# A change to a kernel

A Trainium2 kernel in raw Bass. Each change is traced through the code before it is run; then its result is given, and at the end why.

## The inputs

From the reference program:

~~~python
D_MODEL = 1024
BATCH = 1
SEQ = 1024
DEPTH = 1
HEAD_DIM = 64
N_Q_HEADS = 8
N_KV_HEADS = 2
ATTN_WIDTH = N_Q_HEADS * HEAD_DIM
KV_WIDTH = N_KV_HEADS * HEAD_DIM
CONV_WIDTH = D_MODEL - ATTN_WIDTH
MIX_WIDTH = ATTN_WIDTH + CONV_WIDTH
CONV_KERNEL = 31
WINDOW = 128
BLOCK = 128
ROPE_THETA = 10000.0
EPS = 1e-6
IN_WIDTH = ATTN_WIDTH + 2 * KV_WIDTH + ATTN_WIDTH + 2 * CONV_WIDTH + CONV_WIDTH
kernel_name = "hybrid_swa_sink_conformer_adaln"
_drawn_inputs = setup_inputs
def setup_inputs(seed: int = 0) -> dict:
    key = jax.random.key(seed)
    ks = jax.random.split(key, 16)
    f32 = jnp.float32
    n = lambda k, shape, s: jax.random.normal(k, shape, f32) * s
    return {
        "x": n(ks[0], (BATCH, SEQ, D_MODEL), 1.0),
        "c": n(ks[1], (BATCH, D_MODEL), 1.0),
        "w_ada": n(ks[2], (DEPTH, D_MODEL, 3 * D_MODEL), 0.5 * D_MODEL ** -0.5),
        "b_ada": n(ks[3], (DEPTH, 3 * D_MODEL), 0.02),
        "norm_w": 1.0 + n(ks[4], (DEPTH, D_MODEL), 0.02),
        "w_in": n(ks[5], (DEPTH, D_MODEL, IN_WIDTH), D_MODEL ** -0.5),
        "q_norm_w": 1.0 + n(ks[6], (DEPTH, HEAD_DIM), 0.02),
        "k_norm_w": 1.0 + n(ks[7], (DEPTH, HEAD_DIM), 0.02),
        "sinks": n(ks[8], (DEPTH, N_Q_HEADS), 0.5),
        "conv_w": n(ks[9], (DEPTH, CONV_KERNEL, CONV_WIDTH), CONV_KERNEL ** -0.5),
        "conv_b": n(ks[10], (DEPTH, CONV_WIDTH), 0.02),
        "ln_w": 1.0 + n(ks[11], (DEPTH, CONV_WIDTH), 0.02),
        "ln_b": n(ks[12], (DEPTH, CONV_WIDTH), 0.02),
        "w_out": n(ks[13], (DEPTH, MIX_WIDTH, D_MODEL), MIX_WIDTH ** -0.5),
    }
def setup_inputs(seed=0):
    import zlib
    import numpy as np
    out = dict(_drawn_inputs(seed))
    spreads = {}
    factors = {'b_ada': 7.04,
     'norm_w': 8.0,
     'q_norm_w': 8.0,
     'k_norm_w': 8.0,
     'sinks': 64.0,
     'conv_b': 26.486,
     'ln_w': 39.335,
     'ln_b': 40.595}
    for name, (base, spread) in spreads.items():
        noise = np.random.default_rng([zlib.crc32(name.encode()), seed]).standard_normal(out[name].shape)
        drawn = base * np.exp(spread * noise) if base else spread * noise
        out[name] = __import__('jax').numpy.asarray(drawn.astype(out[name].dtype))
    for name, factor in factors.items():
        out[name] = (out[name] * factor).astype(out[name].dtype)
    return out
~~~

## The kernel

This version passes the check below. Parts that the changes do not touch are left out, as marked.

~~~python
from contextlib import ExitStack
import numpy as np
import concourse.bass as bass
from concourse import mybir
F32 = mybir.dt.float32
F32R = mybir.dt.float32r
U8 = mybir.dt.uint8
ALU = mybir.AluOpType
ACT = mybir.ActivationFunctionType
AX = mybir.AxisListType
P = 128
D = 1024
S = 1024
HALF = 512
KT = D // P
NT = S // P
DH = 64
NH = 8
NKV = 2
GRP = NH // NKV
# ... lines 21 to 23 left out
NCT = 4
# ... lines 25 to 28 left out
def build(nc, x, c, w_ada, b_ada, norm_w, w_in, q_norm_w, k_norm_w, sinks,
          conv_w, conv_b, ln_w, ln_b, w_out, rope_rows, out):
    base = 16512
    def at(name, shape, dtype, offset):
        return nc.alloc_sbuf_tensor_at(name, [P] + shape, dtype, offset=base + offset)
    H_AT, W_AT, RAW_AT, XG_AT, C_AT, S_AT = 0, 65536, 131072, 143360, 176128, 201216
    Z_AT = W_AT
    h = at("h", [2, KT, S], F32R, H_AT)
    wts = at("wts", [4, 2, KT, U], F32R, W_AT)
    sel0 = at("sel0", [NH, P], F32, Z_AT)
    pcur = [at("pcur0", [GRP, P], F32, Z_AT + 4096), at("pcur1", [GRP, P], F32, XG_AT + 24576)]
    pprev = [at("pprev0", [GRP, P], F32, Z_AT + 6144), at("pprev1", [GRP, P], F32, XG_AT + 26624)]
# ... lines 41 to 46 stand in the diff
    cwrows = at("cwrows", [512], F32, Z_AT + 512)
    h32 = at("h32", [2, HALF], F32, Z_AT + 2560)
    junk = at("junk", [D], F32, Z_AT + 6656)
    ada_acc = at("ada_acc", [2, 2, 2, P], F32, Z_AT + 10752)
    vrows2 = at("vrows2", [P], F32, Z_AT + 14848)
    gacc = at("gacc", [D], F32, Z_AT + 10752)
    gdiag = at("gdiag", [NT, P], F32, Z_AT + 8192)
    raw = at("raw", [3, 1024], F32, RAW_AT)
    xs = at("xs", [NT, D], F32, XG_AT)
    att = at("att", [NCT, S], F32, XG_AT)
    gb = at("gb", [NCT, S], F32, XG_AT + 16384)
    sel1 = at("sel1", [NH, P], F32, XG_AT + 16384 + 12288)
    xr = at("xr", [NT, D], F32, XG_AT)
    z = at("z", [NCT, ZW], F32, C_AT)
    cacc = at("cacc", [2, S], F32, C_AT + 4 * 4 * ZW)
    slabs = [at("slab0", [KT, 2, 2 * P], F32, C_AT), at("slab1", [KT, 2, 2 * P], F32, W_AT + 49152)]
    lnbuf = at("lnbuf", [2, ZW], F32, C_AT + 2 * 4 * ZW)
    v = at("v", [5, P], F32, S_AT)
    qT = at("qT", [GRP, P], F32, S_AT + 2560)
    kT = at("kT", [2, P], F32, S_AT + 4608)
    ropr = at("ropr", [P], F32, S_AT + 5632)
    tab = at("tab", [2, 2, NKV, DH], F32, S_AT + 6144)
    gbc = at("gbc", [D], F32, S_AT)
    obuf = at("obuf", [2, HALF], F32, S_AT + 4096)
    spot = [S_AT + 8192]
    places = {}
    def small(name, shape, dtype=F32, over=None):
        if over:
            return at(name, shape, dtype, places[over])
        places[name] = spot[0]
        t = at(name, shape, dtype, spot[0])
# ... lines 78 to 80 left out
    ident = small("ident", [P])
# ... lines 82 to 86 left out
    wqk = small("wqk", [NKV, DH])
# ... lines 88 to 106 left out
    assert spot[0] <= 229344 - base, spot[0]
    C_C, C_NW, C_SH, C_SC, C_GT, C_CB, C_LW, C_LB = 0, 8, 16, 24, 32, 40, 44, 48
    with ExitStack() as ctx:
        def psum(name, shape):
            return ctx.enter_context(nc.psum_tensor(name, [P] + shape, F32))
        def sem(name):
            return ctx.enter_context(nc.semaphore(name))
        pm = psum("pm", [3, HALF])
        ps = psum("ps", [2, HALF])
        tr = psum("tr", [2, HALF])
        pv = psum("pv", [HALF])
        s_vec, s_cw, s_bc = sem("s_vec"), sem("s_cw"), sem("s_bc")
        s_x = [sem(f"s_x{t}") for t in range(NT)]
        s_slab = [[sem(f"s_slab{i}{e}") for e in range(2)] for i in range(2)]
        s_raw = [sem(f"s_raw{i}") for i in range(3)]
        s_rope = sem("s_rope")
        s_xr = [sem(f"s_xr{t}") for t in range(NT)]
        s_out = sem("s_out")
        g_const, g_rsx, g_tab = sem("g_const"), sem("g_rsx"), sem("g_tab")
        g_rs, g_mask = sem("g_rs"), sem("g_mask")
        g_blk0, g_link = sem("g_blk0"), sem("g_link")
        d_ylo, d_fin = sem("d_ylo"), sem("d_fin")
        d_sum, g_rstd, d_gp = sem("d_sum"), sem("g_rstd"), sem("d_gp")
        p_rows, p_xT, p_ada, p_main = sem("p_rows"), sem("p_xT"), sem("p_ada"), sem("p_main")
        p_gcol, p_gbc, p_T, p_S, p_PT, p_PV = sem("p_gcol"), sem("p_gbc"), sem("p_T"), sem("p_S"), sem("p_PT"), sem("p_PV")
        p_mean, p_var, p_bc, p_out = sem("p_mean"), sem("p_var"), sem("p_bc"), sem("p_out")
        d_wlo = sem("d_wlo")
# ... lines 134 to 140 stand in the diff
        d_glu, d_conv, d_gcol, d_ss, d_rope = sem("d_glu"), sem("d_conv"), sem("d_gcol"), sem("d_ss"), sem("d_rope")
        d_prod = sem("d_prod")
        d_cp, d_nmx, d_rden, d_gate, d_ya = sem("d_cp"), sem("d_nmx"), sem("d_rden"), sem("d_gate"), sem("d_ya")
        d_gdiag, d_sq, d_dm, d_var, d_ldiag, d_e, d_v, d_yb, d_o, d_link = (
            sem("d_gdiag"), sem("d_sq"), sem("d_dm"), sem("d_var"), sem("d_ldiag"), sem("d_e"), sem("d_v"),
            sem("d_yb"), sem("d_o"), sem("d_link"))
        units = [(w_in, A0), (w_in, G0), (w_in, G0 + U), (w_in, A0 + U), (w_in, Q0), (w_in, Q0 + U), (w_in, K0),
# ... lines 148 to 177 left out
        def wait_split(engine, u, p=1):
# ... lines 179 to 184 left out
        def piece_source(u, p, raw_like):
# ... lines 186 to 190 left out
            if src is w_out and p == 0:
                return [(raw_like[g * DH:(g + 1) * DH, :, :],
                         src[0, g * 256:(g + 1) * 256, c0:c0 + U].rearrange("(k p) n -> p k n", p=DH)) for g in range(NKV)]
            if transfers(u, p) == 4:
                out_ = []
                for j in range(2):
                    for g in range(NKV):
                        first = GA0 + (4 * g + 2 * ((c0 - GA0) // U) + j) * DH
                        out_.append((raw_like.rearrange("p k (j g d) -> p k j g d", j=2, g=NKV)[:, :, j, g, :],
                                     src[0, p * 512:(p + 1) * 512, first:first + DH].rearrange("(k p) d -> p k d", p=P)))
# ... lines 201 to 226 left out
        def y_src(k, sl):
            return att[:, k, sl] if k < NCT else gb[:, k - NCT, sl]
# ... lines 229 to 245 left out
        def _(sp):
# ... lines 247 to 283 left out
            sp.dma_start(wqk[:, 0, :], q_norm_w.to_broadcast([P, DH])).then_inc(s_bc, 16)
            sp.dma_start(wqk[:, 1, :], k_norm_w.to_broadcast([P, DH])).then_inc(s_bc, 16)
# ... lines 286 to 307 left out
            for i in range(2 * NT + 1):
                sp.wait_ge(d_fin, i + 1)
                t, sl = i % NT, slice(i // NT * HALF, (i // NT + 1) * HALF)
                if i >= 2 * NT - 1:
                    t, sl = NT - 1, slice(HALF + (i - 2 * NT + 1) * U, HALF + (i - 2 * NT + 2) * U)
# ... lines 313 to 315 left out
        def _(gp):
            linked = [0]
            def link(ins):
                linked[0] += 1
                ins.then_inc(g_link, 1)
                gp.wait_ge(g_link, linked[0])
            gp.memset(ones[:, :], 1.0).then_inc(g_const, 1)
            gp.memset(mhalf[:, :], -0.5).then_inc(g_const, 1)
            gp.wait_ge(g_const, 2)
            gp.affine_select(out=ident[:, :], in_=ones[:, :], compare_op=ALU.is_equal, fill=0.0,
                             base=0, pattern=[[-1, P]], channel_multiplier=1).then_inc(g_const, 1)
            link(gp.affine_select(out=junk[:, 0:P], in_=ones[:, :], compare_op=ALU.is_gt, fill=0.0,
                                  base=0, pattern=[[1, P]], channel_multiplier=-1))
            gp.tensor_copy(later[:, :], junk[:, 0:P]).then_inc(g_const, 1)
            def rms_x(t):
                gp.wait_ge(a_ssx, t + 1)
                link(gp.tensor_scalar(tiny[:, t:t + 1], ssx[:, t:t + 1], 1.0 / D, EPS, ALU.mult, ALU.add))
                gp.tensor_tensor(rsx[:, t:t + 1], tiny[:, t:t + 1], mhalf[:, t:t + 1], ALU.pow).then_inc(g_rsx, 1)
            def w_lo(i):
                u, p = pieces[i]
                gp.wait_ge(a_neg, ADDED.index(i) + 1)
                for to, src in piece_source(u, p, whalf(i, 1)):
                    gp.dma_start(to, src, accum_op=ALU.add).then_inc(g_add[ADDED.index(i)], 16)
# ... lines 339 to 342 left out
            gp.wait_ge(s_bc, 48)
            link(gp.tensor_scalar(wqk[:, 0, :], wqk[:, 0, :], DH ** -0.5, None, ALU.mult))
            link(gp.tensor_scalar(nsnk[:, :], snk[:, :], -1.0, None, ALU.mult))
            w_lo(8)
            w_lo(9)
            def tables(t):
                gp.wait_ge(s_rope, 16 * (t + 1))
                if t >= 2:
                    gp.wait_ge(d_rope, t - 1)
                cc = ropr[:, 0:DH].unsqueeze(1).to_broadcast([P, NKV, DH])
                gp.tensor_tensor(tab[:, t % 2, 0, :, :], cc, wqk[:, :, :], ALU.mult)
                for lo, other in ((0, 32), (32, 0)):
                    ss = ropr[:, DH + lo:DH + lo + 32].unsqueeze(1).to_broadcast([P, NKV, 32])
                    last = gp.tensor_tensor(tab[:, t % 2, 1, :, lo:lo + 32], ss, wqk[:, :, other:other + 32], ALU.mult)
                last.then_inc(g_tab, 1)
            def rms_qk(t):
                gp.wait_ge(d_ss, t + 1)
                if t >= 4:
                    gp.wait_ge(a_exp, t - 3)
                    gp.wait_ge(d_nmx, t - 3)
                link(gp.tensor_scalar(tiny[:, 0:10], ssq[:, :], 1.0 / DH, EPS, ALU.mult, ALU.add))
                gp.tensor_tensor(rsq[:, t % 4, :], tiny[:, 0:10], mhalf[:, :], ALU.pow).then_inc(g_rs, 1)
            def masks(b, g):
                gp.wait_ge(a_pt, 2 * b + g + 1)
                if b:
                    gp.affine_select(out=pprev[g][:, :, :], in_=pcur[g][:, :, :], compare_op=ALU.is_gt, fill=0.0,
# ... lines 369 to 376 stand in the diff
            for n in range(12):
                b2, b4, t = n - 2, n - 4, n - 1
                if 0 <= b4 < NT:
                    masks(b4, 0)
                    masks(b4, 1)
                if n == 9:
                    w_lo(17)
# ... lines 384 to 388 left out
                if b2 == 0:
                    gp.wait_ge(a_sel, 2)
                    gp.affine_select(out=sel0[:, :, :], in_=sel0[:, :, :], compare_op=ALU.is_ge, fill=FILL,
                                     base=0, pattern=[[0, NH], [-1, P]], channel_multiplier=1).then_inc(g_blk0, 1)
# ... lines 393 to 399 left out
            gp.wait_ge(d_var, 1)
            link(gp.tensor_scalar(tiny[:, 0:8], ssx[:, :], 1.0 / 512, EPS, ALU.mult, ALU.add))
            gp.tensor_tensor(rsx[:, :], tiny[:, 0:8], mhalf[:, 0:8], ALU.pow).then_inc(g_rstd, 1)
# ... lines 403 to 406 left out
        def _(pe):
            pe.wait_ge(g_const, 4)
            pe.wait_ge(s_vec, 48)
            pe.transpose(pv[:, 0:40], vrows[0:40, :], ident[0:40, 0:40]).then_inc(p_rows, 1)
            def x_transposes(idx):
# ... lines 412 to 416 left out
                for t in range(4):
                    last = pe.transpose(tr[:, k % 2, t * P:(t + 1) * P], xs[:, 4 * half + t, k * P:(k + 1) * P], ident[:, :])
                last.then_inc(p_xT, 1)
            def ada_bank(k):
                return pv if k % 2 == 0 else ps[:, 1, :]
# ... lines 422 to 424 left out
            def cw_rows():
                pe.wait_ge(s_cw, 80)
                pe.transpose(pv[:, 192:204], vrows2[0:12, :], ident[0:12, 0:12])
                for i in range(NCT):
                    last = pe.transpose(pv[:, 64 + 32 * i:64 + 32 * i + TAPS], cwrows[0:TAPS, i * P:(i + 1) * P],
                                        ident[0:TAPS, 0:TAPS])
# ... lines 431 to 447 left out
            def channel_step(out, slot, col, half, k):
                sl = slice(half * HALF, (half + 1) * HALF)
# ... lines 450 to 459 left out
            early = [(pm[:, 0, :], 1, 0), (pm[:, 1, :], 1, P), (pm[:, 2, :], 0, 0), (ps[:, 0, :], 0, P)]
            for k in range(KT):
                if 0 < k < KT - 1:
                    x_transposes(k + 1)
                    if k == 2:
                        pe.wait_ge(a_ab, 4)
                        keep_busy(ps[:, 1, 256:512], 4)
# ... lines 467 to 489 left out
            channel_tile(4, ps[:, 1, :], 2, 0, 0)
            channel_tile(5, pv[:, :], 2, P, 0, each=lambda k: x_transposes(KT + k - 1) if k >= 1 else None)
            pe.wait_ge(a_tanh, 1)
            channel_tile(6, pm[:, 0, :], 1, 0, 1, each=lambda k: x_transposes(KT + k + 7) if k < 1 else None)
            pe.wait_ge(a_tanh, 2)
            channel_tile(7, pm[:, 1, :], 0, 0, 1)
            pe.wait_ge(d_glu, 1)
            channel_tile(8, pm[:, 2, :], 1, P, 1)
            pe.wait_ge(d_glu, 2)
            channel_tile(9, ps[:, 0, :], 0, P, 1)
            def bank(i):
                return pm[:, (i - 10) % 3, :]
            def wait_bank(i):
                j = i - 3
                if j < 16:
                    sem_, value = {10: (a_tanh, 7), 11: (a_tanh, 8), 12: (d_glu, 5), 13: (d_glu, 6),
                                   14: (d_glu, 7), 15: (d_glu, 8)}[j]
# ... lines 507 to 511 left out
            pe.wait_ge(a_tanh, 5)
            channel_tile(10, bank(10), 2, 0, 1)
            pe.wait_ge(d_glu, 3)
            channel_tile(11, bank(11), 2, P, 1)
            wait_split(pe, 3)
            for i in range(12, 16):
                if i == 12:
                    pe.wait_ge(a_tanh, 6)
                else:
                    wait_bank(i)
                channel_tile(i, bank(i), 0, (i - 12) // 2 * P, i % 2)
            pe.wait_ge(d_gp, KT)
            pe.wait_ge(a_h32, 16)
            for i in range(KT):
                last = pe.matmul(tr[:, 0, i:i + 1], gacc[:, i * P:(i + 1) * P], ones[:, 0:1], start=True, stop=True)
            last.then_inc(p_gcol, 1)
            def transpose_qk(b):
                pe.wait_ge(d_rope, b + 1)
                if b == 0:
                    pe.wait_ge(d_gcol, 1)
                else:
                    pe.wait_ge(a_qT, b)
                if b >= 2:
                    pe.wait_ge(a_pt, 2 * (b - 1))
                for j in range(GRP):
                    pe.transpose(tr[:, 0, j * P:(j + 1) * P], rot1[:, j * P:(j + 1) * P], ident[:, :])
                pe.transpose(tr[:, 1, 0:P], rot1[:, 512:640], ident[:, :]).then_inc(p_T, 1)
            def scores(b, jj):
                pe.wait_ge(a_qT, b + 1)
                if b == 0 and jj == 0:
                    pe.wait_ge(d_glu, 4)
                    pe.wait_ge(a_tanh, 3)
                if 2 * b + jj:
                    pe.wait_ge(a_sel, 2 * b + jj)
                if 2 * (b - 1) + jj > 0:
                    pe.wait_ge(d_cp, 2 * (b - 1) + jj)
                for jh in range(2):
                    for g in range(NKV):
                        lhs = qT[g * DH:(g + 1) * DH, 2 * jj + jh, :]
                        if b:
                            o, rhs = ps[:, g, jh * 256:(jh + 1) * 256], kT[g * DH:(g + 1) * DH, :, :]
                        else:
                            o, rhs = ps[:, g, jh * 256:jh * 256 + P], kT[g * DH:(g + 1) * DH, 0, :]
                        last = pe.matmul(o, lhs, rhs, start=True, stop=True)
                last.then_inc(p_S, 1)
            def transpose_p(b):
                pe.wait_ge(a_pn, b + 1)
                pe.wait_ge(a_qT, min(b + 2, NT))
                if b:
                    pe.wait_ge(a_pt, 2 * b)
                s = sel1 if b % 2 else sel0
                for g in range(NKV):
                    for j in range(GRP):
                        last = pe.transpose(tr[:, g, j * P:(j + 1) * P], s[:, (j // 2) * 4 + g * 2 + j % 2, :], ident[:, :])
                    last.then_inc(p_PT, 1)
            def times_v(b):
# ... lines 568 to 583 stand in the diff
                if 0 <= old < NT:
                    if s == 0:
                        transpose_p(old)
                    if s == 6:
                        times_v(old)
                if 0 <= new < NT:
                    if s == 5:
                        transpose_qk(new)
                    if s == 8:
                        scores(new, 0)
                    if s == 12:
                        scores(new, 1)
            wait_split(pe, 4)
            wait_split(pe, 5)
            for t in range(NT):
                ts = slice(t * P, (t + 1) * P)
                for part in range(2):
                    i = 16 + 2 * t + part
                    for k in range(KT):
                        if t == 0 and part == 1 and k % 4 == 0:
                            wait_split(pe, 6, k // 4)
                        attention_step(t, part * KT + k)
# ... lines 606 to 611 left out
                            o = bank(i)[:, 0:256]
                            w_hi, w_lo = wts[:, 1, 0, k, :], wts[:, 1, 1, k, :]
                        x_hi, x_lo = h[:, 0, k, ts], h[:, 1, k, ts]
                        pe.matmul(o, x_hi, w_hi, start=(k == 0), stop=False)
                        pe.matmul(o, x_hi, w_lo, start=False, stop=False)
                        last = pe.matmul(o, x_lo, w_hi, start=False, stop=(k == KT - 1))
                    last.then_inc(p_main, 1)
            def gate_row():
                pe.wait_ge(d_gdiag, 1)
                pe.wait_ge(a_pt, 2 * NT)
                for half in range(2):
                    last = pe.matmul(tr[:, half, :], ones[:, :], gdiag[:, 4 * half:4 * half + 4, :], start=True, stop=True)
                last.then_inc(p_gbc, 1)
            def ln_mean():
                pe.wait_ge(d_sum, 3)
                pe.wait_ge(d_cp, 14)
                for half in range(2):
                    last = pe.matmul(ps[:, half, :], ones[:, :], lnA[:, half * HALF:(half + 1) * HALF], start=True, stop=True)
                last.then_inc(p_mean, 1)
            def ln_var():
                pe.wait_ge(d_sq, NCT - 1)
                pe.wait_ge(a_att, NT)
                for t in range(NT):
                    last = pe.matmul(pv[:, t:t + 1], sq[0][:, t * P:(t + 1) * P], ones[:, 0:1], start=True, stop=True)
                last.then_inc(p_var, 1)
            def ln_scale():
                pe.wait_ge(d_ldiag, 1)
                for half in range(2):
                    last = pe.matmul(ps[:, half, :], ones[:, :], lnbuf[:, 0, half * HALF:(half + 1) * HALF],
# ... lines 641 to 662 left out
            obanks = [tr[:, 0, :], tr[:, 1, :], pm[:, 2, :], pm[:, 0, :], pm[:, 1, :]]
            def out_step(i, k):
                t, n = i % NT, i // NT
                ts = slice(t * P, (t + 1) * P)
# ... lines 667 to 671 left out
            def out_half(k, part):
                t, n = NT - 1, 1
                ts = slice(t * P, (t + 1) * P)
# ... lines 675 to 709 left out
        def _(act):
            linked = [0]
            def link(ins):
                linked[0] += 1
                ins.then_inc(a_link, 1)
                act.wait_ge(a_link, linked[0])
# ... lines 716 to 718 left out
            act.activation(cols[:, 0:40], pv[:, 0:40], ACT.Copy).then_inc(a_cols, 1)
# ... lines 720 to 726 left out
            def w_hi(i):
# ... lines 728 to 733 left out
                act.activation(whalf(i, 0), src, ACT.Copy).then_inc(a_hi, 1)
                if i in ADDED:
                    act.activation(whalf(i, 1), src, ACT.Copy, scale=-1.0).then_inc(a_neg, 1)
            def factors(k):
                act.wait_ge(p_ada, k + 1)
                b = pv if k % 2 == 0 else ps[:, 1, :]
# ... lines 740 to 743 left out
            def ada_products(k):
# ... lines 745 to 749 left out
                for ct in range(2):
                    act.activation(ada_acc[:, k % 2, ct, :, :], slab_of(k, ct), ACT.Copy,
                                   scale=cact[:, ct:ct + 1]).then_inc(a_prod, 1)
            def modulate(idx):
# ... lines 754 to 761 left out
                for dst in (h32[:, idx % 2, :], h[:, 0, k, half * HALF:(half + 1) * HALF]):
                    last = act.activation(dst, tr[:, idx % 2, :], ACT.Identity, scale=modA[:, k:k + 1],
# ... lines 764 to 782 left out
            for k in range(2, KT):
                modulate(k)
                if k == 2:
                    act.wait_ge(p_rows, 2)
                    act.activation(cw[:, :, :], pv[:, 64:192].rearrange("p (i t) -> p i t", t=32)[:, :, 0:TAPS], ACT.Copy,
                                   scale=0.5).then_inc(a_cols, 1)
                    act.activation(cols[:, 40:52], pv[:, 192:204], ACT.Copy).then_inc(a_cols, 1)
# ... lines 790 to 797 left out
            def tanh_g(i, half, src, use):
                act.wait_ge(p_main, use + 1)
                act.activation(z_parted(i, half), parted(src), ACT.Tanh, scale=0.5).then_inc(a_tanh, 1)
            tanh_g(0, 0, pm[:, 0, :], 0)
            tanh_g(1, 0, pm[:, 1, :], 1)
            for idx in range(KT, 2 * KT):
                modulate(idx)
                if idx == KT + 2:
                    tanh_g(2, 0, ps[:, 1, :], 4)
            tanh_g(3, 0, pv[:, :], 5)
# ... lines 808 to 819 left out
            def squares_v(t):
# ... lines 821 to 823 left out
                if t >= 5:
                    act.wait_ge(p_PV, t - 3)
                act.activation(rot2[:, 0:512], bank(16 + 2 * t), ACT.Square)
                act.activation(rot2[:, 512:640], bank(17 + 2 * t)[:, 0:P], ACT.Square)
                act.activation(v[:, t % 5, :], bank(17 + 2 * t)[:, P:2 * P], ACT.Copy, scale=0.5).then_inc(a_v, 1)
            def copy_pt(b, g):
                act.wait_ge(p_PT, 2 * b + g + 1)
# ... lines 831 to 836 stand in the diff
                    act.wait_ge(d_nmx, b + 1)
                    if b:
                        act.wait_ge(d_rden, b)
                for i in range(4 * part, 4 * part + 4):
                    jj, g, jh = i // 4, i // 2 % 2, i % 2
                    head = g * GRP + 2 * jj + jh
                    act.activation(s[:, i, :], s[:, i, :], ACT.Exp, scale=rsq[:, b % 4, head:head + 1],
                                   bias=nmx[:, b % 2, i:i + 1], accum_out=psum_p[:, i:i + 1])
                if part == 1:
                    act.activation(esink[:, :], sdiff[:, :], ACT.Exp).then_inc(a_exp, 1)
            def copy_qk(b):
                act.wait_ge(p_T, b + 1)
                if b:
                    act.wait_ge(p_S, 2 * b)
                act.activation(qT[:, :, :], tr[:, 0, :].rearrange("p (j n) -> p j n", j=GRP), ACT.Copy)
                act.activation(kT[:, b % 2, :], tr[:, 1, 0:P], ACT.Copy).then_inc(a_qT, 1)
            def copy_scores(b, jj):
                s = sel1 if b % 2 else sel0
                act.wait_ge(p_S, 2 * b + jj + 1)
                if b >= 2 and jj == 0:
                    act.wait_ge(p_PT, 2 * (b - 2) + 2)
                src = ps[:, :, :].rearrange("p g (j s n) -> p (g j) s n", j=2, s=2)[:, :, b % 2, :]
                act.activation(s[:, 4 * jj:4 * jj + 4, :], src, ACT.Copy).then_inc(a_sel, 1)
            def normalize(b):
                s = sel1 if b % 2 else sel0
                act.wait_ge(d_rden, b + 1)
                for i in range(NH):
                    last = act.activation(s[:, i, :], s[:, i, :], ACT.Copy, scale=rden[:, i:i + 1])
                last.then_inc(a_pn, 1)
            def copy_att(b):
                act.wait_ge(p_PV, b + 1)
                act.activation(att[:, :, b * P:(b + 1) * P], pv[:, :].rearrange("p (j n) -> p j n", j=GRP),
                               ACT.Copy).then_inc(a_att, 1)
            def tanh_gate(m, half):
                i = 32 + 2 * m + half
                act.wait_ge(p_main, i + 1)
                if m < NCT:
                    if m == 0:
                        act.wait_ge(d_gcol, 1)
                    if m == 2:
                        act.wait_ge(p_PV, NT)
                    if m == 3:
                        act.wait_ge(p_PT, 16)
                    dst = gb[:, m, half * HALF:(half + 1) * HALF]
                else:
                    if m > NCT:
                        act.wait_ge(d_ya, 2 * (m - NCT - 1) + half + 1)
                    dst = obuf[:, half, :]
                act.activation(dst, bank(i), ACT.Tanh, scale=0.5).then_inc(a_tanh, 1)
            for n in range(16):
                t, b2, b3, b4 = n - 1, n - 2, n - 3, n - 4
# ... lines 888 to 893 stand in the diff
                    squares_v(t)
                if 0 <= b3 < NT:
                    exps(b3, 0)
                if 0 <= b2 < NT:
                    copy_qk(b2)
                if 0 <= b3 < NT:
                    exps(b3, 1)
                if 0 <= b2 < NT:
                    copy_scores(b2, 0)
                if n == 7:
                    w_hi(14)
                if 0 <= b4 < NT:
                    copy_att(b4)
                if n == 11:
                    tanh_gate(2, 0)
                    tanh_gate(2, 1)
                if 0 <= b3 < NT:
                    normalize(b3)
                if 0 <= b2 < NT:
                    copy_scores(b2, 1)
# ... lines 914 to 934 left out
                if n == 14:
                    w_hi(25)
                    act.wait_ge(p_gbc, 1)
                    act.wait_ge(p_PV, NT)
                    act.activation(gbc[:, :].rearrange("p (a n) -> p a n", a=2), tr[:, :, :], ACT.Copy).then_inc(a_gbc, 1)
            def y_hi(k, half):
                sl = slice(half * HALF, (half + 1) * HALF)
# ... lines 942 to 946 left out
                act.activation(h[:, 0, k, sl], y_src(k, sl), ACT.Copy).then_inc(a_yhi, 1)
# ... lines 948 to 977 left out
        def _(dve):
# ... lines 979 to 992 left out
            def ada_sums(k, cts=range(2, KT)):
                for ct in cts:
# ... lines 995 to 997 left out
                    if ct < 4:
                        dve.wait_ge(a_prod, 2 * k + ct - 1)
# ... lines 1000 to 1007 left out
            def split_h(idx):
                half, k = idx // KT, idx % KT
                sl = slice(half * HALF, (half + 1) * HALF)
# ... lines 1011 to 1060 left out
            def glu(i, half, src, use, n_tanh):
                dve.wait_ge(p_main, use + 1)
                dve.wait_ge(a_tanh, n_tanh)
                dve.scalar_tensor_tensor(out=z_parted(i, half), in0=z_parted(i, half), scalar=1.0, in1=parted(src),
                                         op0=ALU.add, op1=ALU.mult).then_inc(d_glu, 1)
            done = [0]
            def conv(n):
                for i, what, a in conv_order[done[0]:done[0] + n]:
                    even, odd = conv_out[i][:, 0:HALF], conv_out[i][:, HALF:S]
                    tmp, bias = conv_tmp[i], cols[:, C_CB + i:C_CB + i + 1]
                    if what == "even taps":
                        src, weight = z[:, i, a:a + HALF], cw[:, i, 2 * a:2 * a + 1]
                        if a == 0:
                            dve.wait_ge(d_link, pads)
                            dve.wait_ge(d_glu, (3, 4, 6, 8)[i])
                            if i:
                                dve.wait_ge(d_conv, conv_done(i - 1, "even tokens"))
                            ins = dve.tensor_scalar(even, src, weight, None, ALU.mult)
                        else:
                            dve.wait_ge(d_conv, conv_done(i, what, a - 1))
                            ins = dve.scalar_tensor_tensor(out=even, in0=src, scalar=weight, in1=even, op0=ALU.mult, op1=ALU.add)
                    elif what == "odd taps":
                        src, weight = z[:, i, zw + a:zw + a + HALF + 1], cw[:, i, 2 * a + 1:2 * a + 2]
                        if a == 0:
                            ins = dve.tensor_scalar(tmp, src, weight, None, ALU.mult)
                        else:
                            dve.wait_ge(d_conv, conv_done(i, what, a - 1))
                            ins = dve.scalar_tensor_tensor(out=tmp, in0=src, scalar=weight, in1=tmp, op0=ALU.mult, op1=ALU.add)
                    elif what == "both":
                        dve.wait_ge(d_conv, conv_done(i, "even taps", 15))
                        ins = dve.scalar_tensor_tensor(out=odd, in0=even, scalar=bias, in1=tmp[:, 1:HALF + 1],
                                                       op0=ALU.subtract, op1=ALU.add)
                    elif what == "even tokens":
                        dve.wait_ge(d_conv, conv_done(i, "both"))
                        ins = dve.scalar_tensor_tensor(out=even, in0=even, scalar=bias, in1=tmp[:, 0:HALF], op0=ALU.add, op1=ALU.add)
                    elif what == "fold":
                        ins = dve.tensor_tensor(z[:, i, 0:zw - 1], z[:, i, 0:zw - 1], z[:, i, zw:ZW - 1], ALU.add)
                    else:
                        src, weight = z[:, i, a:a + HALF], cws[:, i, a:a + 1] if a else cw[:, i, 0:1]
                        dve.wait_ge(d_conv, conv_done(i, what, a - 1) if a else conv_done(i, "fold"))
                        ins = dve.scalar_tensor_tensor(out=odd, in0=src, scalar=weight, in1=odd, op0=ALU.mult,
                                                       op1=ALU.add if a else ALU.subtract)
                    ins.then_inc(d_conv, 1)
                done[0] += n
# ... lines 1105 to 1130 left out
            dve.tensor_tensor(gcol[:, :], tr[:, 0, 0:KT], cols[:, C_GT:C_GT + KT], ALU.add).then_inc(d_gcol, 1)
            def bank(i):
                return pm[:, (i - 10) % 3, :]
            def sum_squares(t):
                dve.wait_ge(a_v, t + 1)
                if t:
                    dve.wait_ge(g_rs, t)
                dve.tensor_reduce(ssq[:, :], rot2[:, :].rearrange("p (h d) -> p h d", d=DH), AX.X, ALU.add).then_inc(d_ss, 1)
            def rope_products(t):
# ... lines 1140 to 1143 left out
                for i, heads, lo in ((0, NH, 0), (1, NKV, 512)):
# ... lines 1145 to 1147 left out
                    dve.tensor_tensor(rot0[:, lo:lo + n].rearrange("p (h d) -> p h d", d=DH),
                                      src.rearrange("p (h d) -> p h d", d=DH), co, ALU.mult)
# ... lines 1150 to 1153 left out
            def rope_sums(t):
                dve.wait_ge(d_prod, t + 1)
                if t:
                    dve.wait_ge(p_T, t)
                q0, q2 = (r[:, 0:512].rearrange("p (g j d) -> p g j d", g=NKV, d=DH) for r in (rot0, rot2))
                dve.tensor_tensor(rot1[:, 0:512].rearrange("p (j g d) -> p g j d", g=NKV, d=DH), q0, q2, ALU.add)
                link(dve.tensor_tensor(rot0[:, 512:640], rot0[:, 512:640], rot2[:, 512:640], ALU.add))
            def rope_scale(t):
                dve.wait_ge(g_rs, t + 1)
                dve.tensor_tensor(rot1[:, 512:640].rearrange("p (h d) -> p h d", d=DH),
                                  rot0[:, 512:640].rearrange("p (h d) -> p h d", d=DH),
                                  rsq[:, t % 4, NH:NH + NKV].unsqueeze(2).to_broadcast([P, NKV, DH]),
                                  ALU.mult).then_inc(d_rope, 1)
            def previous_keys(b, jj):
                s = sel1 if b % 2 else sel0
                dve.wait_ge(a_sel, 2 * b + jj + 1)
                src = ps[:, :, :].rearrange("p g (j s n) -> p (g j) s n", j=2, s=2)[:, :, 1 - b % 2, :]
                dve.copy_predicated(s[:, 4 * jj:4 * jj + 4, :], later[:, :].unsqueeze(1).to_broadcast([P, 4, P]),
                                    src).then_inc(d_cp, 1)
            def row_max(b):
# ... lines 1174 to 1176 left out
                else:
                    dve.wait_ge(d_cp, 2 * b)
# ... lines 1179 to 1181 left out
                m = nmx[:, b % 2, :].rearrange("p (jj g jh) -> p jj g jh", jj=2, g=NKV)
                link(dve.tensor_tensor(m, m, rsq[:, b % 4, 0:NH].rearrange("p (g jj jh) -> p jj g jh", g=NKV, jj=2),
                                       ALU.mult))
                link(dve.tensor_tensor(m, m, nsnk[:, :].rearrange("p (g jj jh) -> p jj g jh", g=NKV, jj=2), ALU.min))
                dve.tensor_tensor(sdiff[:, :].rearrange("p (jj g jh) -> p jj g jh", jj=2, g=NKV), m,
                                  snk[:, :].rearrange("p (g jj jh) -> p jj g jh", g=NKV, jj=2), ALU.add).then_inc(d_nmx, 1)
# ... lines 1188 to 1193 left out
            def gate(m, half):
                i = 32 + 2 * m + half
                sl = slice(half * HALF, (half + 1) * HALF)
                dve.wait_ge(a_tanh, 8 + 2 * m + half + 1)
# ... lines 1198 to 1200 left out
                if m >= NCT:
                    j = m - NCT
                    dve.wait_ge(d_gate, 2 * m + half + 1)
                    dve.wait_ge(a_att, NT)
                    dve.tensor_tensor(att[:, j, sl], att[:, j, sl], obuf[:, half, :], ALU.mult).then_inc(d_ya, 1)
            def channel_sum(i):
                dve.wait_ge(d_conv, conv_done(i, "summed taps", 15))
                if i == 1:
                    dve.wait_ge(p_PV, NT)
# ... lines 1210 to 1212 left out
            def minus_mean():
                dve.wait_ge(p_mean, 1)
                for ct in range(NCT):
                    dve.scalar_tensor_tensor(out=conv_out[ct], in0=ps[:, :, :].rearrange("p a n -> p (a n)"),
# ... lines 1217 to 1224 left out
            def variances():
                dve.wait_ge(p_var, 1)
                dve.tensor_copy(ssx[:, :], pv[:, 0:NT]).then_inc(d_var, 1)
            def scale_diagonal():
                dve.wait_ge(g_rstd, 1)
                dve.tensor_tensor(lnbuf[:, 0, 0:S].rearrange("p (t n) -> p t n", t=NT),
                                  ident[:, :].unsqueeze(1).to_broadcast([P, NT, P]),
                                  rsx[:, :].unsqueeze(2).to_broadcast([P, NT, P]), ALU.mult).then_inc(d_ldiag, 1)
            for n in range(16):
                t, b2, b3 = n - 1, n - 2, n - 3
                if n == 0:
                    conv(11)
                if n == 11:
                    dve.wait_ge(g_mask, 2 * NT)
                    conv(5)
# ... lines 1240 to 1245 left out
                if 0 <= t < NT:
                    sum_squares(t)
                    rope_products(t)
                    conv(2)
                    rope_sums(t)
                    conv(1)
                    rope_scale(t)
                if n == 9:
                    conv(9)
                if n == 10:
                    dve.wait_ge(g_mask, 2 * NT - 2)
                    conv(4)
                if 0 <= b3 < NT:
                    denominators(b3)
                    if n > 3:
                        conv(2)
                if n == 10:
                    conv(9)
                if n == 11:
                    conv(12)
                    channel_sum(1)
                if 0 <= b2 < NT:
                    if b2:
                        previous_keys(b2, 0)
                    if n == 7:
                        weights_lo(14)
                        conv(2)
                    else:
                        conv(5 if n == 3 else 4)
                    if b2:
                        previous_keys(b2, 1)
                    if n == 7:
                        weights_lo(15)
                    row_max(b2)
                if n == 1:
                    conv(4)
                if 8 <= n < 15 and n != 10:
                    if n == 12:
                        conv(len(conv_order) - done[0] - 5)
# ... lines 1285 to 1289 left out
                if n == 11:
                    conv(8)
                if n == 12:
                    conv(5)
                    channel_sum(3)
                    dve.wait_ge(p_PT, 16)
                    dve.wait_ge(p_T, NT)
                    dve.tensor_tensor(gdiag[:, :, :], ident[:, :].unsqueeze(1).to_broadcast([P, KT, P]),
                                      gcol[:, :].unsqueeze(2).to_broadcast([P, KT, P]), ALU.mult).then_inc(d_gdiag, 1)
            def normed(i):
                half, ct = i // NCT, i % NCT
                e = conv_half(ct, half)
                dve.tensor_tensor(e, e, ps[:, :, half * (HALF // 2):(half + 1) * (HALF // 2)], ALU.mult).then_inc(d_e, 1)
# ... lines 1303 to 1310 left out
            def y_lo(k, half):
                dve.wait_ge(a_yhi, y_order.index((k, half)) + 1)
                sl = slice(half * HALF, (half + 1) * HALF)
# ... lines 1314 to 1341 left out
            obanks = [tr[:, 0, :], tr[:, 1, :], pm[:, 2, :], pm[:, 0, :], pm[:, 1, :]]
            for i in range(2 * NT + 1):
# ... lines 1344 to 1347 left out
                sl = slice(n * HALF + first, n * HALF + first + width)
# ... lines 1349 to 1354 left out
def rope_table():
    inv = (10000.0 ** (-np.arange(0, DH, 2) / DH)).astype(np.float32)
# ... lines 1357 to 1371 left out
~~~

## The check

Each version is built for the chip and then run in the instruction-level simulator with its race detector on. The run must end, and the outputs must be finite and agree with the reference within bounds. A version can fail by a data race, a semaphore race, a deadlock, NaN or inf, wrong values, a read of memory that it has not written, or a refusal by the build. The simulator fills memory that was never written with NaN and refuses most reads of bytes that still belong to an earlier tile.

## Change 1, to the kernel above

~~~diff
--- before.py
+++ after.py
@@ -41,6 +41,7 @@
     rot0 = at("rot0", [10 * DH], F32, Z_AT + 8192)
     rot1 = at("rot1", [10 * DH], F32, Z_AT + 10752)
     rot2 = at("rot2", [10 * DH], F32, Z_AT + 13312)
+    vmix = at("vmix", [P], F32, Z_AT + 15872)
     lnA = at("lnA", [S], F32, Z_AT)
     lnB = at("lnB", [S], F32, Z_AT + 4096)
     vrows = at("vrows", [P], F32, Z_AT)
@@ -134,7 +135,7 @@
         a_cols, a_ssx, a_h32, a_hi, a_tanh = sem("a_cols"), sem("a_ssx"), sem("a_h32"), sem("a_hi"), sem("a_tanh")
         a_v, a_pt, a_exp, a_qT, a_sel = sem("a_v"), sem("a_pt"), sem("a_exp"), sem("a_qT"), sem("a_sel")
         a_pn, a_att, a_yhi, a_gbc, a_sq, a_ty = sem("a_pn"), sem("a_att"), sem("a_yhi"), sem("a_gbc"), sem("a_sq"), sem("a_ty")
-        a_link, a_prod = sem("a_link"), sem("a_prod")
+        a_link, a_prod, a_mix = sem("a_link"), sem("a_prod"), sem("a_mix")
         g_add = [sem(f"g_add{i}") for i in range(18)]
         a_neg = sem("a_neg")
         d_cact, d_xn, d_ada, a_ab, d_hlo = sem("d_cact"), sem("d_xn"), sem("d_ada"), sem("a_ab"), sem("d_hlo")
@@ -369,8 +370,10 @@
                                      base=0, pattern=[[0, GRP], [-1, P]], channel_multiplier=1).then_inc(g_link, 1)
                     linked[0] += 1
                     gp.wait_ge(g_link, linked[0])
-                gp.affine_select(out=pcur[g][:, :, :], in_=pcur[g][:, :, :], compare_op=ALU.is_ge, fill=0.0,
-                                 base=0, pattern=[[0, GRP], [1, P]], channel_multiplier=-1).then_inc(g_mask, 1)
+                gp.affine_select(out=pcur[g][:, :, 64:P], in_=pcur[g][:, :, 64:P], compare_op=ALU.is_ge, fill=0.0,
+                                 base=64, pattern=[[0, GRP], [1, 64]], channel_multiplier=-1)
+                gp.affine_select(out=pcur[g][0:64, :, 0:64], in_=pcur[g][0:64, :, 0:64], compare_op=ALU.is_ge, fill=0.0,
+                                 base=0, pattern=[[0, GRP], [1, 64]], channel_multiplier=-1).then_inc(g_mask, 1)
             tables(0)
             w_lo(10)
             w_lo(11)
@@ -568,16 +571,23 @@
                 pe.wait_ge(g_mask, 2 * b + 2)
                 pe.wait_ge(a_v, b + 1)
                 if b:
+                    pe.wait_ge(a_mix, b)
                     pe.wait_ge(a_att, b)
                 else:
                     pe.wait_ge(a_tanh, 4)
-                for g in range(NKV):
-                    last = pe.matmul(pv[g * DH:(g + 1) * DH, :], v[:, b % 5, g * DH:(g + 1) * DH], pcur[g][:, :, :],
-                                     start=True, stop=(b == 0))
+                def out(g, half):
+                    return pv[g * DH:(g + 1) * DH, :].rearrange("p (j n) -> p j n", j=GRP)[:, :, half * 64:(half + 1) * 64]
+                for half in range(2):
+                    for g in range(NKV):
+                        rows = vmix[:, g * DH:(g + 1) * DH] if b and half == 0 else v[:, b % 5, g * DH:(g + 1) * DH]
+                        last = pe.matmul(out(g, half), rows, pcur[g][:, :, half * 64:(half + 1) * 64],
+                                         start=(half == 0), stop=(b == 0 and half == 1))
                 if b:
                     for g in range(NKV):
-                        last = pe.matmul(pv[g * DH:(g + 1) * DH, :], v[:, (b - 1) % 5, g * DH:(g + 1) * DH],
-                                         pprev[g][:, :, :], start=False, stop=True)
+                        for half in range(2):
+                            toks = slice(half * 64, (half + 1) * 64)
+                            last = pe.matmul(out(g, half), v[toks, (b - 1) % 5, g * DH:(g + 1) * DH],
+                                             pprev[g][toks, :, toks], start=False, stop=(half == 1))
                 last.then_inc(p_PV, 1)
             def attention_step(n, s):
                 new, old = n - 2, n - 4
@@ -831,6 +841,11 @@
                 if b:
                     act.wait_ge(p_PV, b)
                 act.activation(pcur[g][:, :, :], tr[:, g, :].rearrange("p (j n) -> p j n", j=GRP), ACT.Copy).then_inc(a_pt, 1)
+            def mixed_values(b):
+                act.wait_ge(p_PV, b)
+                act.wait_ge(a_v, b + 1)
+                act.activation(vmix[0:64, :], v[0:64, b % 5, :], ACT.Copy)
+                act.activation(vmix[64:P, :], v[64:P, (b - 1) % 5, :], ACT.Copy).then_inc(a_mix, 1)
             def exps(b, part):
                 s = sel1 if b % 2 else sel0
                 if part == 0:
@@ -888,6 +903,8 @@
                 if 0 <= b4 < NT:
                     copy_pt(b4, 0)
                     copy_pt(b4, 1)
+                    if b4:
+                        mixed_values(b4)
                 if 8 < n < 15 and n != 11:
                     tanh_gate(n - 9, 1)
                 if 0 <= t < NT:
~~~

### Trace

1. Hunks in order.
 - Hunk 1 adds `vmix`, [128] fp32, at `Z_AT + 15872`.
 - Hunk 2 adds semaphore `a_mix`.
 - Hunk 3 splits the `pcur` mask into two `affine_select`s: query columns 64:128 on all partitions, and columns 0:64 on partitions 0:64. Only the second increments `g_mask`.
 - Hunk 4 rewrites `times_v`: a wait on `a_mix`, outputs split into query halves of bank `pv`, `vmix` as stationary operand for half 0, and 64-row matmuls on `pprev`.
 - Hunk 5 adds ACT `mixed_values(b)`, two copies into `vmix`.
 - Hunk 6 calls it after `copy_pt(b4, 1)` when b4 is nonzero.

2. Placement. `rot2` starts at 13312 and takes 10·64·4 = 2560 bytes, so it ends at 15872. `vmix` covers 15872 to 16384, the end of slot 0 of `wts`, since W_AT to RAW_AT is 65536 bytes in four slots. Does an old access of slot 0 remain? Whatever slot they read, the printed channel tiles up to 15 stand before the attention loop. `mixed_values(1)` waits `p_PV` >= 1, which follows them in PE order, and matmuls complete in program order. `gdiag` ends at 12288 and `gacc` at 14848, so neither overlaps. `sq` and some weight destinations stand in omitted lines; no printed writer meets `vmix` while it is live.

3. Semaphore `a_mix`. ACT increments once per b = 1..7, at n = b + 4. `times_v(b)` waits `a_mix` >= b: first trip 1, middle trip (b = 4) 4, last trip 7. These are exact counts from one engine. Could it deadlock? `mixed_values(b)` waits `p_PV` >= b, which `copy_pt(b, ·)` has already awaited, and `a_v` >= b + 1, incremented by `squares_v(b)` at ACT n = b + 1. Both come earlier, so there is no cycle.

4. Lifetime of `v` and `vmix`. `mixed_values(b)` reads `v` slots b % 5 and (b − 1) % 5. Slot (b − 1) % 5 is rewritten by `squares_v(b + 4)` at n = b + 5, after the call at n = b + 4, and it waits `p_PV` >= b + 1, so PE is also done with it. For b = 1, t = 5 waits 2, which suffices. Rewriting `vmix` for b waits `p_PV` >= b, so `times_v(b − 1)` has read it. All 128 partitions are written (0:64, then 64:128) before the increment, which sits on the second copy of a strictly FIFO engine. Nothing reads unwritten bytes.

5. Masks. Does the unsignalled first `affine_select` escape `g_mask`? The two write disjoint columns, so neither depends on the other. The Trainium skill's GPSIMD page says an instruction completes only when all eight cores have signalled, idle cores included, and each core finishes its share of N before N + 1. The second one's completion therefore covers the first. The `pprev` select reads `pcur` beforehand and is followed by a `g_link` wait. The base 64 for columns starting at 64 keeps query >= key correctly.

6. Arithmetic. For b > 0 and queries 0..63, the unmasked keys 64..127 all satisfy key > query, so they are previous-block probabilities; `vmix` rows 64..127 hold previous values. Keys 0..63 are causal against current values. The remaining previous part is key > query within 0..63, supplied by `pprev[0:64, :, 0:64]`. For queries 64..127, `v` with masked `pcur` gives the current part, and previous keys exist only in 64..127. The sum is complete and nothing is counted twice. For b = 0, half 0 uses `v` with unmasked keys 64..127, but `sel0` was filled with `FILL` where key > query before the exponentials. `FILL` is not printed, though the row sums already include those exponentials, so they must vanish.

7. PSUM bits. For g = 0, the half-0 matmul with `start=True` clears the bits of bank `pv` over quadrants 0 and 1; g = 1 does so over quadrants 2 and 3. Half 1 with `start=False` then finds clear bits and overwrites. A strided output sets bits only on its own columns, as the Trainium skill's PSUM page states. The later `pprev` matmuls find set bits and add. Both halves form one group, with the stop on its last member. Each output has 4·64 = 256 columns, inside the bank.

8. Row tiles. The new loop issues, for g = 0:
 `v[toks, (b - 1) % 5, ...]`, `pprev[g][toks, :, toks]` with toks 0:64, then 64:128, both into `pv[0:64, ...]`. The first uses array rows 0..63 and the second rows 64..127, so they occupy different row tiles. Is there anything between them that makes the second wait? No instruction and no wait lies between; only `last.then_inc(p_PV, 1)` comes after all four. Different column halves do not separate them: same bank, same quadrants 0 and 1. For g = 1, quadrants 2 and 3 repeat the pattern.

9. Does PE queue order close this? The Trainium skill's PSUM page says different row tiles cannot access one bank at the same time, that software must synchronise them, and that such writes into one bank × quadrant were measured to raise the collision error at four or more fp32 columns. Here there are 256 columns. Completing in program order does not prevent the overlap, because 64-row tiles run concurrently. The removed matmuls used all 128 rows, so they had no second row tile. By contrast `scores` also alternates rows 0:64 and 64:128, but sends g = 0 to `ps[:, 0]` and g = 1 to `ps[:, 1]`, one bank per row tile. The first occurrence is `times_v(1)`, repeated through b = 7.

10. Legality of the rest. `vmix` copies are SBUF to SBUF on ACT, starting at partitions 0 and 64. Matmul operands both start at 0 or both at 64, with outputs at 0 or 64. The local `out` helper shadows the DRAM argument only inside `times_v`. No refusal is visible.

11. Weighing. Semaphores, lifetimes, values and accumulation bits close. The one open place is step 8: from the second block on, unsynchronised matmuls of different row tiles write the same `pv` bank and quadrants. The forecast is a PSUM bank conflict, counted as a data race; the doubt is whether the check models concurrency within TensorE.

Verdict before the run: it fails with a data race (chance of passing: 36 in 100).

### Result

The version failed with a data race.

~~~text
PsumBankConflict: PSUM bank conflict (core 0): PE WRITE(pv) and the earlier PE WRITE(pv) both use PSUM bank 7, partitions 0-31, and nothing orders them: the earlier instruction is PE instruction #815 and engine PE is only synchronized with PE instructions through #787. PSUM collision: two Tensor Engine matmuls from different row tiles (stationary operands at SBUF partitions 0 and 64, tiling mode 64x64) write the same PSUM bank quadrant (partitions 0-63 and 0-63) without ordering. The PE array runs different row tiles of one tiling mode concurrently; on trn2 this is NRT error 1004 (PSUM_COLLISION) at 4 or more fp32 columns per matmul and silently wrong sums at 1-2 columns.
Prior Instruction I-1508 :  PE Matmult out=[dt.float32@pv_set:[[512, 64], [128, 4], [1, 64]]] in=[dt.float32@pprev0_54_set:[[512, 64], [128, 4], [1, 64]], dt.float32@v_81_set:[[640, 64], [1, 64]]] start_tensor_calc=False stop_tensor_calc=False tile_size=(64, 64) tile_position=(0, 0) 
Current Instruction I-1509 :  PE Matmult out=[dt.float32@pv_set+64:[[512, 64], [128, 4], [1, 64]]] in=[dt.float32@pprev0_54_set+32832:[[512, 64], [128, 4], [1, 64]], dt.float32@v_81_set+40960:[[640, 64], [1, 64]]] start_tensor_calc=False stop_tensor_calc=True tile_size=(64, 64) tile_position=(64, 0) 
~~~

## Trying a fix

Step 8 found this. The message's #1508 and #1509 instructions (I-1508, I-1509) are the `pprev[g][toks, :, toks]` matmuls for g = 0, both in mode 64x64, at `tile_position` (0, 0) and (64, 0), writing `pv` (bank 7) quadrants 0 and 1 at offsets 0 and 64.

~~~diff
--- before.py
+++ after.py
@@ -587,6 +587,7 @@
                         for half in range(2):
                             toks = slice(half * 64, (half + 1) * 64)
-                            last = pe.matmul(out(g, half), v[toks, (b - 1) % 5, g * DH:(g + 1) * DH],
-                                             pprev[g][toks, :, toks], start=False, stop=(half == 1))
+                            keys = slice(0, (half + 1) * 64)
+                            last = pe.matmul(out(g, half), v[keys, (b - 1) % 5, g * DH:(g + 1) * DH],
+                                             pprev[g][keys, :, toks], start=False, stop=(half == 1))
                 last.then_inc(p_PV, 1)
             def attention_step(n, s):
~~~

Half 0 keeps keys 0:64; half 1 now takes all 128 rows, so no `times_v` operand starts at partition 64. The added rows of `pprev` hold keys 0..63 against queries 64..127, which the `is_gt` select filled with 0.0, and `v` there is finite and still live, so sums stay. No count or space changes. The 128-row to 64-row switch before I-1508 was not refused; the switch back, and omitted writers over `vmix`, are the remaining risks. Chance of passing: 87 in 100.

The patched version passed the check.

The pass confirms that with both `pprev` products starting at row 0 the conflict is gone, and that the zeros added to half 1 leave the values within bounds; the patched version was not run on a chip. It cures the fault and gives up the 64-row product for half 1 only. The names "#1508 and #1509" in the paragraph before the patch are I-1508 and I-1509: the # numbers printed are #815 and #787. The forecast's "no `times_v` operand starts at partition 64" is true of the inputs, while `pv[g * DH:(g + 1) * DH, :]` starts there for g = 1.

## Why change 1 failed

The rule that decides the case stands in the message and on the Trainium skill's PSUM page: matmuls from different row tiles of one tiling mode must not write one bank quadrant unsynchronised. Before the change every product in `times_v` used all 128 rows, so queue order was enough.

A chip would be harmed: each matmul writes 4·64 = 256 columns, and the page measured error 1004 at four or more.

The trace in hindsight. The forecast was right. Steps 8 and 9 decided it, and both hold. Step 2 rested partly on left-out lines about slot 0, and step 6 on an unprinted `FILL`, inferred from the row sums; the patched version keeps both `vmix` and the unmasked keys of half 0, and it passed. The failing run settles the doubt in step 11: the checker does model concurrent row tiles within TensorE.

To carry over. When a full-row matmul is split into partial-row matmuls at different SBUF start partitions, list the PSUM bank and quadrants each one writes: two row tiles of one tiling mode writing one bank quadrant with no synchronisation can collide, even on disjoint columns and in program order on one engine.
